# A change to a kernel

A Trainium2 kernel in Tile for eight cores. Each change is traced through the code before it is run; then its result is given, and at the end why.

## The inputs

From the reference program:

~~~python
D_MODEL = 1024
BATCH = 1
SEQ = 1024
DEPTH = 1
ATT_HEAD_DIM = 64
ATT_HEADS = (D_MODEL // 2) // ATT_HEAD_DIM
ATT_W = ATT_HEADS * ATT_HEAD_DIM
IDX_HEADS = 4
IDX_DIM = 64
TOPK_MAX = 256
Q_BLOCK = 128
HG_KDIM = 128
HG_VDIM = 128
HG_HEADS = (D_MODEL // 2) // HG_VDIM
HG_W = HG_HEADS * HG_VDIM
HG_CHUNK = 64
MIX_W = ATT_W + HG_W
D_FF = 4 * D_MODEL
ROPE_THETA = 10000.0
ALPHA = (2.0 * DEPTH) ** 0.25
BETA = (8.0 * DEPTH) ** -0.25
LN_EPS = 1e-5
RMS_EPS = 1e-6
SPLIT_SIZES = (ATT_W, ATT_W, ATT_W,
               IDX_HEADS * IDX_DIM, IDX_DIM, IDX_HEADS,
               HG_HEADS * HG_KDIM, HG_HEADS * HG_KDIM,
               HG_W, HG_W)
N_IN_COLS = sum(SPLIT_SIZES)
kernel_name = "hymba_dsa_hgrn2_deepnorm"
_drawn_inputs = setup_float32
def setup_float32(seed: int = 0) -> dict:
    key = jax.random.key(0)
    ks = jax.random.split(key, 12)
    f32 = jnp.float32
    x = jax.random.normal(ks[0], (BATCH, SEQ, D_MODEL), f32)
    w_in = jax.random.normal(ks[1], (DEPTH, D_MODEL, N_IN_COLS), f32) * D_MODEL ** -0.5
    w_o = jax.random.normal(ks[2], (DEPTH, MIX_W, D_MODEL), f32) * (MIX_W ** -0.5 * BETA)
    lb_logits = jax.random.normal(ks[3], (DEPTH + 1, HG_HEADS, HG_KDIM), f32) * 0.5
    hg_norm_g = 1.0 + 0.02 * jax.random.normal(ks[4], (DEPTH, HG_HEADS, HG_VDIM), f32)
    ln1_g = 1.0 + 0.02 * jax.random.normal(ks[5], (DEPTH, D_MODEL), f32)
    ln1_b = 0.02 * jax.random.normal(ks[6], (DEPTH, D_MODEL), f32)
    w_up = jax.random.normal(ks[7], (DEPTH, D_MODEL, D_FF), f32) * D_MODEL ** -0.5
    w_down = jax.random.normal(ks[8], (DEPTH, D_FF, D_MODEL), f32) * (D_FF ** -0.5 * BETA)
    ln2_g = 1.0 + 0.02 * jax.random.normal(ks[9], (DEPTH, D_MODEL), f32)
    ln2_b = 0.02 * jax.random.normal(ks[10], (DEPTH, D_MODEL), f32)
    return {"x": x, "w_in": w_in, "w_o": w_o, "lb_logits": lb_logits, "hg_norm_g": hg_norm_g,
            "ln1_g": ln1_g, "ln1_b": ln1_b, "w_up": w_up, "w_down": w_down,
            "ln2_g": ln2_g, "ln2_b": ln2_b}
def setup_float32(seed=0):
    import zlib
    import numpy as np
    out = dict(_drawn_inputs(seed))
    spreads = {}
    factors = {}
    for name, (base, spread) in spreads.items():
        noise = np.random.default_rng([zlib.crc32(name.encode()), seed]).standard_normal(out[name].shape)
        drawn = base * np.exp(spread * noise) if base else spread * noise
        out[name] = __import__('jax').numpy.asarray(drawn.astype(out[name].dtype))
    for name, factor in factors.items():
        out[name] = (out[name] * factor).astype(out[name].dtype)
    return out
def setup_inputs():
    return {k: jnp.asarray(v).astype(jnp.bfloat16) for k, v in setup_float32(0).items()}
~~~

## The kernel

This version passes the check below. Parts that the changes do not touch are left out, as marked.

~~~python
import numpy as np
from ml_dtypes import bfloat16 as BFN
import concourse.bass as bass
from concourse import mybir
from concourse.alu_op_type import AluOpType as alu
from concourse.dve_ops import TENSOR_ADD_SAT
AF = mybir.ActivationFunctionType
BF = mybir.dt.bfloat16
F32 = mybir.dt.float32
AX = mybir.AxisListType
ET = mybir.EngineType
ALL = [list(range(8))]
K1, K2 = 7, 7
SB = float(2.0 ** 100)
W2 = 1.25
ALPHA = float(2.0 ** 0.25)
def input_shard_spec():
    return {"x": (None, ("core_a", "core_b", "hbm"), None)}
def _consts():
    pos = np.arange(1024, dtype=np.float32)
    inv = np.power(np.float32(10000.0), -np.arange(32, dtype=np.float32) / np.float32(32))
    ang = pos[:, None] * inv[None, :]
    cos, sin = np.cos(ang), np.sin(ang)
# ... lines 24 to 26 left out
    offs = []
    for n, w in ((K1, 1.0), (K2, W2)):
        for _ in range(n):
            w = w / 2.0
            offs += [-255.5, 0.5 * w, -0.5 * w]
    offs = np.tile(np.array(offs, np.float32), (1024, 1))
    tab = np.concatenate([cos, sin, m, offs], axis=1).astype(np.float32)
    idx = np.arange(1024, dtype=np.float32)
    cm = np.where(idx[None, :] <= pos[:, None], np.float32(0.0), np.float32(-1e18)).astype(BFN)
    tri = (np.arange(128)[:, None] <= np.arange(128)[None, :]).astype(np.float32)
# ... lines 37 to 42 left out
def kernel(tc, ins, outs):
    nc = tc.nc
    V, A, P, T, S = nc.vector, nc.scalar, nc.gpsimd, nc.tensor, nc.sync
    tab_np, cm_np, id_np, misc_np = _consts()
    tab_d = nc.inline_tensor(tab_np, "tabc")
    cm_d = nc.inline_tensor(cm_np, "cmaskc")
# ... lines 49 to 54 left out
    with tc.sbuf_pool(name="wts", bufs=1) as wp, tc.sbuf_pool(name="act", bufs=1) as sp, \
            tc.sbuf_pool(name="rot", bufs=2) as rp, tc.sbuf_pool(name="prb", bufs=3) as ap, \
            tc.tile_pool(name="psb", bufs=2, space=bass.MemoryType.PSUM) as pb, \
            tc.tile_pool(name="psm", bufs=2, space=bass.MemoryType.PSUM) as pm, \
            tc.tile_pool(name="pst", bufs=2, space=bass.MemoryType.PSUM) as pt, \
            tc.manual_schedule(engines={ET.PE, ET.Activation, ET.DVE, ET.Pool, ET.SP}):
        def sync_dep(a, b, why):
            tc.add_manual_dep(a.ins, b.ins.name,
                              mybir.DependencyInfo(mybir.DependencyClass.Sync, mybir.DependencyReason.DATA), reason=why)
        def wload(name, tag, c0, n=512):
            wt = wp.tile([128, 8, n], BF, name=name, tag=tag)
            d = S.dma_start(out=wt[:], in_=w_in[:, :, c0:c0 + n])
            return wt, d
        x_sb = sp.tile([128, 1024], BF, name="x_sb")
        A.dma_start(out=x_sb[:], in_=ins["x"][0])
        idb = sp.tile([128, 128], BF, name="idb")
        A.dma_start(out=idb[:], in_=id_d[:, :])
        w_idx = wp.tile([128, 8, 324], BF, name="w_idx", tag="w_idx")
        A.dma_start(out=w_idx[:], in_=w_in[:, :, 1536:1860])
        pid = S.partition_id()
        A.preload_act_table_set("natural_log_exp_and_others")
        tab = sp.tile([128, 72 + 3 * (K1 + K2)], F32, name="tab")
        S.dma_start(out=tab[:], in_=tab_d[bass.ds(pid * 128, 128), :])
        sm8 = sp.tile([24, 128], BF, name="sm8")
        S.dma_start(out=sm8[0:8, :], in_=ins["lb_logits"].rearrange("l h k -> (l h) k"))
        S.dma_start(out=sm8[8:16, :], in_=ins["ln1_g"][0].rearrange("(k p) -> k p", p=128))
        S.dma_start(out=sm8[16:24, :], in_=ins["ln1_b"][0].rearrange("(k p) -> k p", p=128))
        w_f, _ = wload("w_f", "u3", 2372)
        w_k, _ = wload("w_k", "u0", 512)
        cos, sin, mcol = tab[:, 0:32], tab[:, 32:64], tab[:, 64:72]
        ones = sp.tile([128, 1], BF, name="ones")
        P.memset(ones[:], 1.0)
        t0 = sp.tile([128, 2], F32, name="t0")
        P.memset(t0[:, 0:1], 0.5)
        P.memset(t0[:, 1:2], 0.0)
        epsr = sp.tile([128, 2], F32, name="epsr")
        P.memset(epsr[:, 0:1], 1e-6)
        P.memset(epsr[:, 1:2], 1e-5)
        kx = sp.tile([128, 4, 640], BF, name="kx")
        P.memset(kx[:], 0.0)
        om = sp.tile([128, 8], F32, name="om")
        P.tensor_scalar(out=om[:], in0=mcol, scalar1=-1.0, scalar2=1.0, op0=alu.mult, op1=alu.add)
        def transposes(t, src, n, o=0):
            for i in range(n):
                T.transpose(t[:, o + i, :], src[:, i * 128:(i + 1) * 128], idb[:])
        def tps():
            return pt.tile([128, 8, 128], BF, name="tp")
        warm = sp.tile([128, 512], BF, name="warm", tag="z0")
        V.memset(warm[:], 0.0)
        def warmup(n):
            w_ps = pm.tile([128, 512], F32, name="mm")
            for i in range(n):
                T.matmul(w_ps[:], warm[:, 0:128], warm[:], start=(i == 0), stop=(i == n - 1))
        warmup(6)
        xt_ps = tps()
        transposes(xt_ps, x_sb, 8)
        xT = sp.tile([128, 8, 128], BF, name="xT", tag="xT")
        V.tensor_copy(xT[:], xt_ps[:])
        def rope(eng, dst, src, nh, tmp1, tmp2):
            s4 = src.rearrange("p (h t d) -> p h t d", t=2, d=32)
            a4 = tmp1.rearrange("p (h t d) -> p h t d", t=2, d=32)
            b4 = tmp2.rearrange("p (h t d) -> p h t d", t=2, d=32)
            d4 = dst.rearrange("p (h t d) -> p h t d", t=2, d=32)
            c4 = cos.unsqueeze(1).unsqueeze(1).to_broadcast([128, nh, 2, 32])
            s3 = sin.unsqueeze(1).to_broadcast([128, nh, 32])
            eng.tensor_tensor(out=a4, in0=s4, in1=c4, op=alu.mult)
            eng.tensor_tensor(out=b4[:, :, 0, :], in0=s4[:, :, 1, :], in1=s3, op=alu.mult)
            eng.tensor_tensor(out=b4[:, :, 1, :], in0=s4[:, :, 0, :], in1=s3, op=alu.mult)
            eng.tensor_tensor(out=d4[:, :, 0, :], in0=a4[:, :, 0, :], in1=b4[:, :, 0, :], op=alu.subtract)
            eng.tensor_tensor(out=d4[:, :, 1, :], in0=a4[:, :, 1, :], in1=b4[:, :, 1, :], op=alu.add)
        def proj_rows(w, n=512):
            ps = pm.tile([128, 512], F32, name="mm")
            for k in range(8):
                T.matmul(ps[:, 0:n], xT[:, k, :], w[:, k, :], start=(k == 0), stop=(k == 7))
            return ps
        def proj_cols(w):
            ps = pm.tile([128, 512], F32, name="mm")
            for h in range(4):
                for k in range(8):
                    T.matmul(ps[:, h * 128:(h + 1) * 128], w[:, k, h * 128:(h + 1) * 128], xT[:, k, :],
                             start=(k == 0), stop=(k == 7))
            return ps
        def allgather(dst, src, stream=None, before=None):
            with tc.collective(replica_groups=ALL, shared_outs=[dst], sems=1, stream=stream) as cc:
                (recv,) = cc.sems
                if before:
                    before()
                inc = cc.remote_dma_broadcast_einops(dst, src, remote_sem=recv, repeat="R p f -> S p R f")
                cc.wait_inc(recv, inc, acquire=[dst])
        ix_ps = proj_rows(w_idx, 324)
        ixr = sp.tile([128, 384], BF, name="ixr")
        r1 = sp.tile([128, 320], F32, name="r1", tag="h1")
        r2 = sp.tile([128, 320], F32, name="r2", tag="h2")
        rope(V, ixr[:, 256:320], ix_ps[:, 256:320], 1, r1[:, 256:320], r2[:, 256:320])
        V.tensor_copy(ixr[:, 320:384], ixr[:, 256:320])
        it_ps = tps()
        T.transpose(it_ps[:, 2, :], ixr[:, 256:384], idb[:])
        ik_mine = sp.tile([128, 128], BF, name="ik_mine")
        V.tensor_copy(ik_mine[:], it_ps[:, 2, :])
        ik_all = sp.tile([128, 8, 128], BF, name="ik_all", tag="key")
        allgather(ik_all[:], ik_mine[:])
        rope(V, ixr[:, 0:256], ix_ps[:, 0:256], 4, r1[:, 0:256], r2[:, 0:256])
        iw = sp.tile([128, 4], F32, name="iw")
        V.tensor_copy(iw[:], ix_ps[:, 320:324])
        iq_ps = tps()
        transposes(iq_ps, ixr, 2)
        iqT = sp.tile([128, 2, 128], BF, name="iqT")
        A.copy(iqT[:], iq_ps[:, 0:2, :])
        T.transpose(iq_ps[:, 4, 0:24], sm8[:], idb[0:24, 0:24])
        smT = sp.tile([128, 24], F32, name="smT")
        V.tensor_copy(smT[:], iq_ps[:, 4, 0:24])
        lb = sp.tile([128, 8], F32, name="lb")
        V.tensor_tensor(out=lb[:, 0:4], in0=smT[:, 4:8], in1=smT[:, 0:4], op=alu.subtract)
        A.activation(out=lb[:, 4:8], in_=lb[:, 0:4], func=AF.Exp)
        V.tensor_scalar(out=lb[:, 4:8], in0=lb[:, 4:8], scalar1=1.0, scalar2=None, op0=alu.add)
        V.reciprocal(out=lb[:, 0:4], in_=lb[:, 4:8])
        V.tensor_scalar(out=lb[:, 4:8], in0=lb[:, 0:4], scalar1=-1.0, scalar2=1.0, op0=alu.mult, op1=alu.add)
        f_ps = pm.tile([128, 512], F32, name="mm")
        def f_proj(h, ks):
            for k in ks:
                T.matmul(f_ps[:, h * 128:(h + 1) * 128], w_f[:, k, h * 128:(h + 1) * 128], xT[:, k, :],
                         start=(k == 0), stop=(k == 7))
        acc = sp.tile([128, 1024], F32, name="acc", tag="acc")
        for h in range(4):
            lg = pb.tile([128, 1024], F32, name="big")
            hs = (h % 2) * 64
            for c in range(2):
                mm0 = T.matmul(lg[:, c * 512:(c + 1) * 512], iqT[hs:hs + 64, h // 2, :],
                               ik_all[hs:hs + 64, c * 4:(c + 1) * 4, :], start=True, stop=True)
                if h == 0 and c == 0:
                    cm = sp.tile([128, 1024], BF, name="cm", tag="cm")
                    d = S.dma_start(out=cm[:], in_=cm_d[bass.ds(pid * 128, 128), :])
                    sync_dep(d, mm0, "indexer gather first")
            if h == 0:
                V.tensor_scalar(out=acc[:], in0=lg[:], scalar1=0.0, scalar2=iw[:, 0:1], op0=alu.max, op1=alu.mult)
            else:
                rl = rp.tile([128, 1024], F32, name="rl", tag="rl")
                A.activation(out=rl[:], in_=lg[:], func=AF.Relu)
                V.scalar_tensor_tensor(out=acc[:], in0=rl[:], scalar=iw[:, h:h + 1], in1=acc[:], op0=alu.mult, op1=alu.add)
            if h == 1:
                f_proj(0, range(0, 4))
            if h == 2:
                f_proj(0, range(4, 8))
        for h in range(1, 4):
            f_proj(h, range(8))
        misc = sp.tile([128, 896], BF, name="misc")
        S.dma_start(out=misc[:], in_=misc_d[:, :])
        tri, reset, ahi, alo = misc[:, 0:128], misc[:, 128:640], misc[:, 640:768], misc[:, 768:896]
        w_v, _ = wload("w_v", "u1", 1024)
        w_hq, _ = wload("w_hq", "s0", 1860)
        w_q, _ = wload("w_q", "u2", 0)
        w_i, _ = wload("w_i", "s1", 2884)
        w_g, _ = wload("w_g", "s2", 3396)
        ng = sp.tile([128, 512], BF, name="ng")
        S.dma_start(out=ng[:], in_=ins["hg_norm_g"][0].rearrange("h v -> (h v)").partition_broadcast(128))
        wo_sb = wp.tile([128, 8, 1024], BF, name="wo_sb")
        ea = sp.tile([128, 512], F32, name="ea", tag="h1")
        A.activation(out=ea[:], in_=f_ps[:], func=AF.Relu, bias=40.0)
        A.activation(out=ea[:], in_=ea[:], func=AF.Exp, scale=-1.0, bias=40.0)
        l1 = sp.tile([128, 512], F32, name="l1", tag="h2")
        A.activation(out=l1[:], in_=ea[:], func=AF.Ln, bias=1.0)
        l2 = sp.tile([128, 512], F32, name="l2", tag="h3")
# ... lines 217 to 219 left out
        P.tensor_tensor(out=l2[:], in0=l2[:], in1=l1[:], op=alu.subtract)
        kv_mine = sp.tile([128, 1024], BF, name="kv_mine", tag="kvm")
        hold = {}
        km = sp.tile([128, 512], F32, name="km")
        q1 = sp.tile([128, 512], F32, name="q1", tag="h4")
        q2 = sp.tile([128, 512], F32, name="q2", tag="h5")
        kv_all = sp.tile([128, 8, 1024], BF, name="kv_all", tag="kvall")
        def make_kv():
            k_ps = proj_rows(w_k)
            k_sb = sp.tile([128, 512], F32, name="k_sb", tag="ksb")
            A.copy(k_sb[:], k_ps[:])
            A.activation(out=km[:], in_=l1[:], func=AF.Exp, scale=-1.0)
            v_ps = proj_rows(w_v)
            A.copy(kv_mine[:, 512:1024], v_ps[:])
            k_r = sp.tile([128, 512], BF, name="k_r", tag="kqr")
            rope(P, k_r[:], k_sb[:], 8, q1[:], q2[:])
            P.tensor_scalar(out=km[:], in0=km[:], scalar1=-1.0, scalar2=1.0, op0=alu.mult, op1=alu.add)
            hq_ps = proj_cols(w_hq)
            hold["hq"] = hq = sp.tile([128, 512], F32, name="hq", tag="h1")
            for h in range(4):
                sl = slice(h * 128, (h + 1) * 128)
                A.activation(out=hq[:, sl], in_=hq_ps[:, sl], func=AF.Copy, scale=lb[:, 4 + h:5 + h])
            kt_ps = tps()
            transposes(kt_ps, k_r, 4)
            A.copy(kv_mine[:, 0:512].rearrange("p (a b) -> p a b", a=4), kt_ps[:, 0:4, :])
        allgather(kv_all[:], kv_mine[:], before=make_kv)
        hq = hold["hq"]
        seen = sp.tile([1, 16], BF, name="seen")
        S.dma_start(out=seen[:, 0:8], in_=kv_all[0:1, 0, 0:8])
# ... lines 249 to 251 left out
        q_sb = sp.tile([128, 512], F32, name="q_sb", tag="ksb")
        A.copy(q_sb[:], qp_ps[:])
        cc_ = sp.tile([128, 512], F32, name="cc_", tag="h3b")
        edx = wp.tile([128, 1024], F32, name="edx", tag="w_idx")
        cmx, ed = edx[:, 0:512], edx[:, 512:1024]
        dl = sp.tile([128, 260], F32, name="dl")
        dl_all = sp.tile([128, 8, 260], F32, name="dl_all")
        hv = sp.tile([128, 512], BF, name="hv")
        qd = sp.tile([128, 512], BF, name="qd")
        qb = sp.tile([128, 512], BF, name="qb")
        q_r = sp.tile([128, 512], BF, name="q_r", tag="kqr")
        qT = sp.tile([128, 4, 128], BF, name="qT")
        atm = sp.tile([128, 512], BF, name="atm")
        gn = sp.tile([128, 512], F32, name="gn", tag="h2")
        def stage_scan():
# ... lines 267 to 274 left out
            rr = sp.tile([128, 4, 5], F32, name="rr")
# ... lines 276 to 278 left out
            ee = sp.tile([128, 4, 4, 4], F32, name="ee")
# ... lines 280 to 283 left out
            e0 = sp.tile([128, 4, 4], F32, name="e0")
            A.activation(out=e0[:], in_=rr[:, :, 0:4], func=AF.Exp)
            def make_dl():
                P.tensor_tensor(out=qd[:], in0=hq[:], in1=ed[:], op=alu.mult)
                kf = sp.tile([128, 4, 4, 32], BF, name="kf")
# ... lines 289 to 295 left out
                kfT = sp.tile([128, 4, 128], BF, name="kfT")
                A.copy(kfT[:], kft_ps[:, 0:4, :])
                dl_ps = pm.tile([128, 512], F32, name="mm")
# ... lines 299 to 313 left out
            gsb = sp.tile([128, 512], F32, name="gsb", tag="h1")
            gs = sp.tile([128, 512], F32, name="gs", tag="h3")
# ... lines 316 to 320 left out
            at_ps = pm.tile([128, 512], F32, name="mm")
# ... lines 322 to 327 left out
            P.tensor_tensor(out=gn[:], in0=gs[:], in1=ng[:], op=alu.mult)
        def stage_mask():
            V.tensor_tensor(out=atm[:].rearrange("p (h t) -> p h t", h=4), in0=hold["at"][:].rearrange("p (h t) -> p h t", h=4),
                            in1=tri.unsqueeze(1).to_broadcast([128, 4, 128]), op=alu.mult)
        st = sp.tile([128, 8], F32, name="st")
        am = sp.tile([128, 1024], F32, name="am", tag="am")
        V.tensor_reduce(out=st[:, 0:1], in_=acc[:], axis=AX.X, op=alu.min)
        V.tensor_tensor_reduce(out=am[:], in0=acc[:], in1=cm[:], scale=1.0, scalar=-1e30, op0=alu.add, op1=alu.max, accum_out=st[:, 1:2])
        V.tensor_scalar(out=st[:, 2:3], in0=st[:, 1:2], scalar1=st[:, 0:1], scalar2=1e-18, op0=alu.subtract, op1=alu.max)
        V.tensor_scalar(out=st[:, 3:4], in0=st[:, 2:3], scalar1=1.0 + 2.0 ** -6, scalar2=None, op0=alu.mult)
        V.reciprocal(out=st[:, 4:5], in_=st[:, 3:4])
        key = sp.tile([128, 1024], BF, name="key", tag="key")
        V.tensor_scalar(out=key[:], in0=am[:], scalar1=st[:, 0:1], scalar2=st[:, 4:5], op0=alu.subtract, op1=alu.mult)
        V.tensor_scalar(out=st[:, 5:6], in0=st[:, 0:1], scalar1=st[:, 4:5], scalar2=-1.0, op0=alu.mult, op1=alu.mult)
        A.activation(out=am[:], in_=am[:], func=AF.Identity, scale=st[:, 4:5], bias=st[:, 5:6])
        junk = sp.tile([128, 1024], BF, name="junk", tag="junk")
        cnt = sp.tile([128, K1 + K2 + 1], F32, name="cnt")
        fills = {2: stage_scan, K1 + 4: stage_mask}
        def bisect(tcur, w, n, base):
            for i in range(n):
                w = w / 2.0
                xab = rp.tile([128, 3], F32, name="xab")
                o = 72 + 3 * (base + i)
                V.tensor_scalar(out=xab[:], in0=tab[:, o:o + 3], scalar1=tcur, scalar2=None, op0=alu.add)
                V.tensor_scalar(out=junk[:], in0=key[:], scalar1=tcur, scalar2=None, op0=alu.is_ge, op1=alu.add,
                                accum_out=cnt[:, base + i:base + i + 1])
                tn = rp.tile([128, 1], F32, name="tn")
                V.custom_op(TENSOR_ADD_SAT, out=tn[:], in0=cnt[:, base + i:base + i + 1], in1=xab[:, 0:1], s0=xab[:, 1:2], s1=xab[:, 2:3])
                tcur = tn[:]
                if base + i in fills:
                    fills[base + i]()
            return tcur
        t1 = bisect(t0[:, 0:1], 1.0, K1, 0)
        cen = sp.tile([128, 1], F32, name="cen")
        V.tensor_scalar(out=cen[:], in0=t1, scalar1=-(2.0 ** -10), scalar2=None, op0=alu.add)
        key = sp.tile([128, 1024], BF, name="key2", tag="key2")
        V.tensor_scalar(out=key[:], in0=am[:], scalar1=cen[:], scalar2=128.0, op0=alu.subtract, op1=alu.mult)
        t3 = bisect(t0[:, 1:2], W2, K2, K1)
        wl = W2 / 2.0 ** K2
        st2 = sp.tile([128, 3], F32, name="st2")
        V.tensor_scalar(out=st2[:, 0:1], in0=t3, scalar1=0.5 * wl, scalar2=None, op0=alu.add)
        V.tensor_scalar(out=st2[:, 1:2], in0=t3, scalar1=-0.5 * wl, scalar2=None, op0=alu.add)
        gt = sp.tile([128, 1024], BF, name="gt", tag="key")
        V.tensor_scalar(out=gt[:], in0=key[:], scalar1=st2[:, 0:1], scalar2=None, op0=alu.is_ge, op1=alu.add,
                        accum_out=cnt[:, K1 + K2:K1 + K2 + 1])
        V.tensor_scalar(out=junk[:], in0=key[:], scalar1=st2[:, 1:2], scalar2=None, op0=alu.is_ge)
        eq = sp.tile([128, 1024], BF, name="eq", tag="cm")
        V.tensor_tensor(out=eq[:], in0=junk[:], in1=gt[:], op=alu.subtract)
        V.tensor_scalar(out=st[:, 7:8], in0=cnt[:, K1 + K2:K1 + K2 + 1], scalar1=-1.0, scalar2=256.0, op0=alu.mult, op1=alu.add)
        gts = sp.tile([128, 1024], BF, name="gts", tag="acc")
        A.activation(out=gts[:], in_=gt[:], func=AF.Copy, scale=SB, bias=-SB)
        cum = sp.tile([128, 1024], F32, name="cum", tag="am")
        V.tensor_tensor_scan(out=cum[:], data0=ones[:].to_broadcast([128, 1024]), data1=eq[:], initial=0.0, op0=alu.mult, op1=alu.add)
        mb = sp.tile([128, 1024], BF, name="mb")
        V.scalar_tensor_tensor(out=mb[:], in0=cum[:], scalar=st[:, 7:8], in1=eq[:], op0=alu.is_le, op1=alu.mult)
        V.scalar_tensor_tensor(out=mb[:], in0=mb[:], scalar=SB, in1=gts[:], op0=alu.mult, op1=alu.add)
        g2 = sp.tile([128, 4, 1024], BF, name="g2")
        for i, nme in enumerate(("ln1_g", "ln1_b", "ln2_g", "ln2_b")):
            S.dma_start(out=g2[:, i, :], in_=ins[nme][0].partition_broadcast(128))
        wus, wds = [], []
        slots = [("s3", "u3"), ("u0", "u1"), ("u2", "s0"), ("s1", "s2")]
        def ffn_load(n):
            if n == 4:
                both = sp.tile([128, 8192], BF, name="wx", tag="kvall")
                wu = both[:, 0:4096].rearrange("p (k f) -> p k f", k=8)
                wd = both[:, 4096:8192].rearrange("p (k f) -> p k f", k=4)
            else:
                su, sd = slots[n if n < 4 else n - 5]
                wu = wp.tile([128, 8, 512], BF, name=f"wu{n}", tag=su)[:]
                wd = wp.tile([128, 4, 1024], BF, name=f"wd{n}", tag=sd)[:]
            S.dma_start(out=wu, in_=w_up[:, :, n * 512:(n + 1) * 512])
            S.dma_start(out=wd, in_=w_dn[:, n * 4:(n + 1) * 4])
            wus.append(wu)
            wds.append(wd)
        for n in range(4):
            ffn_load(n)
        mix = sp.tile([128, 1024], BF, name="mix", tag="kvm")
        mixT = sp.tile([128, 4, 128], BF, name="mixT", tag="xT")
        def stage_state():
            dpr = sp.tile([128, 8, 4], F32, name="dpr")
            P.tensor_tensor(out=dpr[:], in0=dl_all[:, :, 256:260], in1=mcol.unsqueeze(2).to_broadcast([128, 8, 4]), op=alu.mult)
            P.tensor_tensor(out=dpr[:], in0=dpr[:], in1=om[:].unsqueeze(2).to_broadcast([128, 8, 4]), op=alu.add)
            wsc = sp.tile([128, 8, 4], F32, name="wsc")
            P.memset(wsc[:, 6, :], 1.0)
            for c in range(5, -1, -1):
                P.tensor_tensor(out=wsc[:, c, :], in0=wsc[:, c + 1, :], in1=dpr[:, c + 1, :], op=alu.mult)
            P.tensor_tensor(out=wsc[:, 0:7, :], in0=wsc[:, 0:7, :], in1=mcol[:, 0:7].unsqueeze(2).to_broadcast([128, 7, 4]), op=alu.mult)
            s_ps = pm.tile([128, 512], F32, name="mm")
            for c in range(7):
                uc = rp.tile([128, 512], BF, name="uc", tag="hr")
                P.tensor_tensor(out=uc[:].rearrange("p (h v) -> p h v", h=4), in0=dl_all[:, c, 0:256].bitcast(BF).rearrange("p (h v) -> p h v", h=4),
                                in1=wsc[:, c, :].unsqueeze(2).to_broadcast([128, 4, 128]), op=alu.mult)
                T.matmul(s_ps[:], idb[:], uc[:], start=(c == 0), stop=(c == 6))
            s_in = sp.tile([128, 512], BF, name="s_in")
            A.copy(s_in[:], s_ps[:])
            ho_ps = pm.tile([128, 512], F32, name="mm")
            for h in range(4):
                sl = slice(h * 128, (h + 1) * 128)
                T.matmul(ho_ps[:, sl], atm[:, sl], hv[:, sl], start=True, stop=False)
                T.matmul(ho_ps[:, sl], qb[:, sl], s_in[:, sl], start=False, stop=True)
            ms = sp.tile([128, 4], F32, name="ms")
            jk = sp.tile([128, 512], BF, name="jk", tag="kqr")
            for h in range(4):
                sl = slice(h * 128, (h + 1) * 128)
                A.activation(out=jk[:, sl], in_=ho_ps[:, sl], func=AF.Square, accum_out=ms[:, h:h + 1])
            A.activation(out=ms[:], in_=ms[:], func=AF.Ln, scale=1.0 / 128, bias=epsr[:, 0:1])
            A.activation(out=ms[:], in_=ms[:], func=AF.Exp, scale=-0.5)
            hraw = sp.tile([128, 512], F32, name="hraw", tag="h5")
            for h in range(4):
                sl = slice(h * 128, (h + 1) * 128)
                A.activation(out=hraw[:, sl], in_=ho_ps[:, sl], func=AF.Copy, scale=ms[:, h:h + 1])
            P.tensor_tensor(out=mix[:, 512:1024], in0=hraw[:], in1=gn[:], op=alu.mult)
        stage_state()
        o_ps = pm.tile([128, 512], F32, name="mm")
        nmx = sp.tile([128, 8], F32, name="nmx")
        smx = sp.tile([128, 8], F32, name="smx")
        rs = sp.tile([128, 8], F32, name="rs")
        pks, pts = {}, {}
        y_ps = None
        def qk(h):
            hs = (h % 2) * 64
            s_ = pb.tile([128, 1024], F32, name="big")
            for c in range(2):
                T.matmul(s_[:, c * 512:(c + 1) * 512], qT[hs:hs + 64, h // 2, :],
                         kv_all[hs:hs + 64, c * 4:(c + 1) * 4, (h // 2) * 128:(h // 2 + 1) * 128], start=True, stop=True)
            sn = rp.tile([128, 1024], F32, name="sn", tag="rl")
            V.tensor_tensor_reduce(out=sn[:], in0=s_[:], in1=mb[:], scale=-0.125, scalar=3e38, op0=alu.add, op1=alu.min,
                                   accum_out=nmx[:, h:h + 1])
            p_ = ap.tile([128, 1024], BF, name="p_")
            A.activation(out=p_[:], in_=sn[:], func=AF.Exp, scale=-1.0, bias=nmx[:, h:h + 1], accum_out=smx[:, h:h + 1])
            pks[h] = p_
        def ptrans(h):
            tp = tps()
            transposes(tp, pks[h], 8)
            pT = rp.tile([128, 8, 128], BF, name="pT")
            if h % 2 == 0:
                V.tensor_copy(pT[:], tp[:])
            else:
                A.copy(pT[:], tp[:])
            pts[h] = pT
        def pv(h):
            for r in range(8):
                T.matmul(o_ps[:, h * 64:(h + 1) * 64], pts[h][:, r, :], kv_all[:, r, 512 + h * 64:512 + (h + 1) * 64],
                         start=(r == 0), stop=(r == 7))
            if h % 2:
                j = h // 2
                V.reciprocal(out=rs[:, h - 1:h + 1], in_=smx[:, h - 1:h + 1])
                V.tensor_tensor(out=mix[:, j * 128:(j + 1) * 128].rearrange("p (h d) -> p h d", h=2),
                                in0=o_ps[:, j * 128:(j + 1) * 128].rearrange("p (h d) -> p h d", h=2),
                                in1=rs[:, h - 1:h + 1].unsqueeze(2).to_broadcast([128, 2, 64]), op=alu.mult)
        def ymm(lhsT, w2, start=False, stop=False):
            for c in range(2):
                T.matmul(y_ps[:, c * 512:(c + 1) * 512], lhsT, w2(c), start=start, stop=stop)
        def wo_k(k):
            return lambda c: wo_sb[:, k, c * 512:(c + 1) * 512]
        mixT_h = sp.tile([128, 4, 128], BF, name="mixT_h", tag="x1T0")
        def mix_chunk(j, eng):
            tp = tps()
            T.transpose(tp[:, 0, :], mix[:, j * 128:(j + 1) * 128], idb[:])
            if eng is V:
                V.tensor_copy(mixT[:, j, :], tp[:, 0, :])
            else:
                A.copy(mixT[:, j, :], tp[:, 0, :])
        mh_ps = None
        for s in range(11):
            if s < 8:
                qk(s)
            if s == 8:
                y_ps = pb.tile([128, 1024], F32, name="big")
                ymm(ahi, lambda c: x_sb[:, c * 512:(c + 1) * 512], start=True)
                ymm(alo, lambda c: x_sb[:, c * 512:(c + 1) * 512])
            if 2 <= s <= 9:
                ptrans(s - 2)
            if s == 6:
# ... lines 502 to 504 left out
            if s == 8:
                for k in range(4, 8):
# ... lines 507 to 509 left out
        for j in range(4):
            mix_chunk(j, V if j == 3 else A)
            ymm(mixT[:, j, :], wo_k(j), stop=(j == 3))
        for n in range(4, 8):
            ffn_load(n)
        def ln_stats(ps):
            bst = rp.tile([128, 2, 6], F32, name="bst")
            for c in range(2):
                V.bn_stats(out=bst[:, c, :], in_=ps[:, c * 512:(c + 1) * 512])
            mv = rp.tile([128, 4], F32, name="mv")
            V.bn_aggr(out=mv[:, 0:2], in_=bst[:])
            V.tensor_scalar(out=mv[:, 3:4], in0=mv[:, 0:1], scalar1=-1.0, scalar2=None, op0=alu.mult)
            A.activation(out=mv[:, 2:3], in_=mv[:, 1:2], func=AF.Ln, bias=epsr[:, 1:2])
            A.activation(out=mv[:, 2:3], in_=mv[:, 2:3], func=AF.Exp, scale=-0.5)
            A.activation(out=mv[:, 3:4], in_=mv[:, 3:4], func=AF.Copy, scale=mv[:, 2:3])
            return mv
        def ln_norm(z, ps, mv):
            A.activation(out=z[0][:], in_=ps[:, 0:512], func=AF.Identity, scale=mv[:, 2:3], bias=mv[:, 3:4])
            V.tensor_scalar(out=z[1][:], in0=ps[:, 512:1024], scalar1=mv[:, 2:3], scalar2=mv[:, 3:4], op0=alu.mult, op1=alu.add)
        mv1 = ln_stats(y_ps)
        z1 = [sp.tile([128, 512], BF, name=f"z1{c}", tag=f"z{c}") for c in range(2)]
        ln_norm(z1, y_ps, mv1)
        x1Ts = []
        for c in (1, 0):
            zt_ps = tps()
            transposes(zt_ps, z1[c], 4)
            xt = sp.tile([128, 4, 128], BF, name=f"x1T{c}", tag=f"x1T{c}")
# ... lines 537 to 543 left out
        x1 = sp.tile([128, 1024], BF, name="x1", tag="key2")
# ... lines 545 to 548 left out
        d_ps = pb.tile([128, 1024], F32, name="big")
        h2s = {}
        def up(n):
            h_ps = pm.tile([128, 512], F32, name="mm")
            for f in range(4):
                for k in range(8):
                    T.matmul(h_ps[:, f * 128:(f + 1) * 128], wus[n][:, k, f * 128:(f + 1) * 128], x1Ts[k // 4][:, k % 4, :],
                             start=(k == 0), stop=(k == 7))
            hr = rp.tile([128, 4, 128], BF, name="hr", tag="hr")
            A.activation(out=hr[:].rearrange("p a b -> p (a b)"), in_=h_ps[:], func=AF.Relu)
            h2 = rp.tile([128, 4, 128], BF, name="h2")
            V.tensor_tensor(out=h2[:], in0=hr[:], in1=hr[:], op=alu.mult)
            h2s[n] = h2
        def down(n):
            for f in range(4):
                for c in range(2):
                    T.matmul(d_ps[:, c * 512:(c + 1) * 512], h2s[n][:, f, :], wds[n][:, f, c * 512:(c + 1) * 512],
                             start=(n == 0 and f == 0), stop=(n == 7 and f == 3))
        up(0)
        for n in range(1, 8):
            up(n)
            down(n - 1)
            if n == 4:
                for a in (ahi, alo):
                    for c in range(2):
                        T.matmul(d_ps[:, c * 512:(c + 1) * 512], a, x1[:, c * 512:(c + 1) * 512], start=False, stop=False)
        down(7)
        mv2 = ln_stats(d_ps)
        z2 = [sp.tile([128, 512], BF, name=f"z2{c}", tag=f"z{c}") for c in range(2)]
        ln_norm(z2, d_ps, mv2)
        yo = sp.tile([128, 1024], BF, name="yo", tag="junk")
# ... lines 580 to 583 left out
        y_all = sp.tile([128, 8, 1024], BF, name="y_all", tag="kvall")
        allgather(y_all[:], yo[:], stream="out")
        S.dma_start(out=outs[0][0].rearrange("(r p) f -> p r f", p=128), in_=y_all[:])
~~~

## The check

Each version is built for the chip and then run in the instruction-level simulator with its race detector on. The run must end, and the outputs must be finite and agree with the reference within bounds. A version can fail by a data race, a semaphore race, a deadlock, NaN or inf, wrong values, a read of memory that it has not written, or a refusal by the build. The simulator fills memory that was never written with NaN and refuses most reads of bytes that still belong to an earlier tile. Tile gives a tile its slot at its first write; tiles of one tag take their slots in the order in which the code first writes them, while other ready work may be reordered; a deadlock over slots is found when the kernel is built.

## Change 1, to the kernel above

~~~diff
--- before.py
+++ after.py
@@ -3,7 +3,6 @@
 import concourse.bass as bass
 from concourse import mybir
 from concourse.alu_op_type import AluOpType as alu
-from concourse.dve_ops import TENSOR_ADD_SAT
 AF = mybir.ActivationFunctionType
 BF = mybir.dt.bfloat16
 F32 = mybir.dt.float32
@@ -24,13 +23,7 @@
     m = np.zeros((1024, 8), np.float32)
     for c in range(8):
         m[c * 128:(c + 1) * 128, :c] = 1.0
-    offs = []
-    for n, w in ((K1, 1.0), (K2, W2)):
-        for _ in range(n):
-            w = w / 2.0
-            offs += [-255.5, 0.5 * w, -0.5 * w]
-    offs = np.tile(np.array(offs, np.float32), (1024, 1))
-    tab = np.concatenate([cos, sin, m, offs], axis=1).astype(np.float32)
+    tab = np.concatenate([cos, sin, m], axis=1).astype(np.float32)
     idx = np.arange(1024, dtype=np.float32)
     cm = np.where(idx[None, :] <= pos[:, None], np.float32(0.0), np.float32(-1e18)).astype(BFN)
     tri = (np.arange(128)[:, None] <= np.arange(128)[None, :]).astype(np.float32)
@@ -73,13 +66,12 @@
         A.dma_start(out=w_idx[:], in_=w_in[:, :, 1536:1860])
         pid = S.partition_id()
         A.preload_act_table_set("natural_log_exp_and_others")
-        tab = sp.tile([128, 72 + 3 * (K1 + K2)], F32, name="tab")
+        tab = sp.tile([128, 72], F32, name="tab")
         S.dma_start(out=tab[:], in_=tab_d[bass.ds(pid * 128, 128), :])
         sm8 = sp.tile([24, 128], BF, name="sm8")
         S.dma_start(out=sm8[0:8, :], in_=ins["lb_logits"].rearrange("l h k -> (l h) k"))
         S.dma_start(out=sm8[8:16, :], in_=ins["ln1_g"][0].rearrange("(k p) -> k p", p=128))
         S.dma_start(out=sm8[16:24, :], in_=ins["ln1_b"][0].rearrange("(k p) -> k p", p=128))
-        w_f, _ = wload("w_f", "u3", 2372)
         w_k, _ = wload("w_k", "u0", 512)
         cos, sin, mcol = tab[:, 0:32], tab[:, 32:64], tab[:, 64:72]
         ones = sp.tile([128, 1], BF, name="ones")
@@ -99,15 +91,19 @@
                 T.transpose(t[:, o + i, :], src[:, i * 128:(i + 1) * 128], idb[:])
         def tps():
             return pt.tile([128, 8, 128], BF, name="tp")
-        warm = sp.tile([128, 512], BF, name="warm", tag="z0")
+        warm = sp.tile([128, 512], BF, name="warm")
         V.memset(warm[:], 0.0)
         def warmup(n):
-            w_ps = pm.tile([128, 512], F32, name="mm")
+            w_ps = pt.tile([128, 512], F32, name="wps", tag="tp")
             for i in range(n):
                 T.matmul(w_ps[:], warm[:, 0:128], warm[:], start=(i == 0), stop=(i == n - 1))
+        ik_all = sp.tile([128, 8, 128], BF, name="ik_all", tag="key")
+        ik_cc = tc.collective(replica_groups=ALL, shared_outs=[ik_all[:]], sems=1)
+        cc = ik_cc.__enter__()
         warmup(6)
         xt_ps = tps()
         transposes(xt_ps, x_sb, 8)
+        warmup(2)
         xT = sp.tile([128, 8, 128], BF, name="xT", tag="xT")
         V.tensor_copy(xT[:], xt_ps[:])
         def rope(eng, dst, src, nh, tmp1, tmp2):
@@ -142,6 +138,7 @@
                 inc = cc.remote_dma_broadcast_einops(dst, src, remote_sem=recv, repeat="R p f -> S p R f")
                 cc.wait_inc(recv, inc, acquire=[dst])
         ix_ps = proj_rows(w_idx, 324)
+        warmup(2)
         ixr = sp.tile([128, 384], BF, name="ixr")
         r1 = sp.tile([128, 320], F32, name="r1", tag="h1")
         r2 = sp.tile([128, 320], F32, name="r2", tag="h2")
@@ -150,9 +147,19 @@
         it_ps = tps()
         T.transpose(it_ps[:, 2, :], ixr[:, 256:384], idb[:])
         ik_mine = sp.tile([128, 128], BF, name="ik_mine")
-        V.tensor_copy(ik_mine[:], it_ps[:, 2, :])
-        ik_all = sp.tile([128, 8, 128], BF, name="ik_all", tag="key")
-        allgather(ik_all[:], ik_mine[:])
+        sent = V.tensor_copy(ik_mine[:], it_ps[:, 2, :])
+        ik_inc = cc.remote_dma_broadcast_einops(ik_all[:], ik_mine[:], remote_sem=cc.sems[0], repeat="R p f -> S p R f")
+        cc.wait_inc(cc.sems[0], ik_inc, acquire=[ik_all[:]])
+        ik_cc.__exit__(None, None, None)
+        w_f, d = wload("w_f", "u3", 2372)
+        sync_dep(d, sent, "indexer gather first")
+        cm = sp.tile([128, 1024], BF, name="cm", tag="cm")
+        S.dma_start(out=cm[:], in_=cm_d[bass.ds(pid * 128, 128), :])
+        k_ps = pm.tile([128, 512], F32, name="mm")
+        def k_proj(ks):
+            for k in ks:
+                T.matmul(k_ps[:], xT[:, k, :], w_k[:, k, :], start=(k == 0), stop=(k == 7))
+        k_proj(range(0, 5))
         rope(V, ixr[:, 0:256], ix_ps[:, 0:256], 4, r1[:, 0:256], r2[:, 0:256])
         iw = sp.tile([128, 4], F32, name="iw")
         V.tensor_copy(iw[:], ix_ps[:, 320:324])
@@ -161,6 +168,7 @@
         iqT = sp.tile([128, 2, 128], BF, name="iqT")
         A.copy(iqT[:], iq_ps[:, 0:2, :])
         T.transpose(iq_ps[:, 4, 0:24], sm8[:], idb[0:24, 0:24])
+        k_proj(range(5, 8))
         smT = sp.tile([128, 24], F32, name="smT")
         V.tensor_copy(smT[:], iq_ps[:, 4, 0:24])
         lb = sp.tile([128, 8], F32, name="lb")
@@ -169,38 +177,39 @@
         V.tensor_scalar(out=lb[:, 4:8], in0=lb[:, 4:8], scalar1=1.0, scalar2=None, op0=alu.add)
         V.reciprocal(out=lb[:, 0:4], in_=lb[:, 4:8])
         V.tensor_scalar(out=lb[:, 4:8], in0=lb[:, 0:4], scalar1=-1.0, scalar2=1.0, op0=alu.mult, op1=alu.add)
-        f_ps = pm.tile([128, 512], F32, name="mm")
-        def f_proj(h, ks):
-            for k in ks:
-                T.matmul(f_ps[:, h * 128:(h + 1) * 128], w_f[:, k, h * 128:(h + 1) * 128], xT[:, k, :],
-                         start=(k == 0), stop=(k == 7))
+        k_r = sp.tile([128, 512], BF, name="k_r", tag="kqr")
+        q1 = sp.tile([128, 512], F32, name="q1", tag="h4")
+        q2 = sp.tile([128, 512], F32, name="q2", tag="h5")
+        rope(V, k_r[:], k_ps[:], 8, q1[:], q2[:])
         acc = sp.tile([128, 1024], F32, name="acc", tag="acc")
-        for h in range(4):
+        rls = {}
+        def logits(h):
             lg = pb.tile([128, 1024], F32, name="big")
             hs = (h % 2) * 64
             for c in range(2):
-                mm0 = T.matmul(lg[:, c * 512:(c + 1) * 512], iqT[hs:hs + 64, h // 2, :],
-                               ik_all[hs:hs + 64, c * 4:(c + 1) * 4, :], start=True, stop=True)
-                if h == 0 and c == 0:
-                    cm = sp.tile([128, 1024], BF, name="cm", tag="cm")
-                    d = S.dma_start(out=cm[:], in_=cm_d[bass.ds(pid * 128, 128), :])
-                    sync_dep(d, mm0, "indexer gather first")
-            if h == 0:
-                V.tensor_scalar(out=acc[:], in0=lg[:], scalar1=0.0, scalar2=iw[:, 0:1], op0=alu.max, op1=alu.mult)
+                T.matmul(lg[:, c * 512:(c + 1) * 512], iqT[hs:hs + 64, h // 2, :],
+                         ik_all[hs:hs + 64, c * 4:(c + 1) * 4, :], start=True, stop=True)
+            if h == 1:
+                V.tensor_scalar(out=acc[:], in0=lg[:], scalar1=0.0, scalar2=iw[:, 1:2], op0=alu.max, op1=alu.mult)
             else:
-                rl = rp.tile([128, 1024], F32, name="rl", tag="rl")
-                A.activation(out=rl[:], in_=lg[:], func=AF.Relu)
-                V.scalar_tensor_tensor(out=acc[:], in0=rl[:], scalar=iw[:, h:h + 1], in1=acc[:], op0=alu.mult, op1=alu.add)
-            if h == 1:
-                f_proj(0, range(0, 4))
-            if h == 2:
-                f_proj(0, range(4, 8))
-        for h in range(1, 4):
-            f_proj(h, range(8))
+                rls[h] = rp.tile([128, 1024], F32, name="rl", tag="rl")
+                A.activation(out=rls[h][:], in_=lg[:], func=AF.Relu)
+        def accumulate(h):
+            V.scalar_tensor_tensor(out=acc[:], in0=rls[h][:], scalar=iw[:, h:h + 1], in1=acc[:], op0=alu.mult, op1=alu.add)
+        logits(0)
+        logits(1)
+        accumulate(0)
+        kt_ps = tps()
+        transposes(kt_ps, k_r, 4)
+        logits(2)
+        accumulate(2)
+        logits(3)
+        accumulate(3)
+        f_ps = proj_cols(w_f)
+        w_v, _ = wload("w_v", "u1", 1024)
         misc = sp.tile([128, 896], BF, name="misc")
         S.dma_start(out=misc[:], in_=misc_d[:, :])
         tri, reset, ahi, alo = misc[:, 0:128], misc[:, 128:640], misc[:, 640:768], misc[:, 768:896]
-        w_v, _ = wload("w_v", "u1", 1024)
         w_hq, _ = wload("w_hq", "s0", 1860)
         w_q, _ = wload("w_q", "u2", 0)
         w_i, _ = wload("w_i", "s1", 2884)
@@ -221,27 +230,18 @@
         kv_mine = sp.tile([128, 1024], BF, name="kv_mine", tag="kvm")
         hold = {}
         km = sp.tile([128, 512], F32, name="km")
-        q1 = sp.tile([128, 512], F32, name="q1", tag="h4")
-        q2 = sp.tile([128, 512], F32, name="q2", tag="h5")
         kv_all = sp.tile([128, 8, 1024], BF, name="kv_all", tag="kvall")
         def make_kv():
-            k_ps = proj_rows(w_k)
-            k_sb = sp.tile([128, 512], F32, name="k_sb", tag="ksb")
-            A.copy(k_sb[:], k_ps[:])
+            A.copy(kv_mine[:, 0:512].rearrange("p (a b) -> p a b", a=4), kt_ps[:, 0:4, :])
             A.activation(out=km[:], in_=l1[:], func=AF.Exp, scale=-1.0)
             v_ps = proj_rows(w_v)
             A.copy(kv_mine[:, 512:1024], v_ps[:])
-            k_r = sp.tile([128, 512], BF, name="k_r", tag="kqr")
-            rope(P, k_r[:], k_sb[:], 8, q1[:], q2[:])
             P.tensor_scalar(out=km[:], in0=km[:], scalar1=-1.0, scalar2=1.0, op0=alu.mult, op1=alu.add)
             hq_ps = proj_cols(w_hq)
             hold["hq"] = hq = sp.tile([128, 512], F32, name="hq", tag="h1")
             for h in range(4):
                 sl = slice(h * 128, (h + 1) * 128)
                 A.activation(out=hq[:, sl], in_=hq_ps[:, sl], func=AF.Copy, scale=lb[:, 4 + h:5 + h])
-            kt_ps = tps()
-            transposes(kt_ps, k_r, 4)
-            A.copy(kv_mine[:, 0:512].rearrange("p (a b) -> p a b", a=4), kt_ps[:, 0:4, :])
         allgather(kv_all[:], kv_mine[:], before=make_kv)
         hq = hold["hq"]
         seen = sp.tile([1, 16], BF, name="seen")
@@ -339,20 +339,20 @@
         key = sp.tile([128, 1024], BF, name="key", tag="key")
         V.tensor_scalar(out=key[:], in0=am[:], scalar1=st[:, 0:1], scalar2=st[:, 4:5], op0=alu.subtract, op1=alu.mult)
         V.tensor_scalar(out=st[:, 5:6], in0=st[:, 0:1], scalar1=st[:, 4:5], scalar2=-1.0, op0=alu.mult, op1=alu.mult)
-        A.activation(out=am[:], in_=am[:], func=AF.Identity, scale=st[:, 4:5], bias=st[:, 5:6])
         junk = sp.tile([128, 1024], BF, name="junk", tag="junk")
         cnt = sp.tile([128, K1 + K2 + 1], F32, name="cnt")
-        fills = {2: stage_scan, K1 + 4: stage_mask}
+        def stage_am():
+            A.activation(out=am[:], in_=am[:], func=AF.Identity, scale=st[:, 4:5], bias=st[:, 5:6])
+        fills = {1: stage_scan, 3: stage_am}
         def bisect(tcur, w, n, base):
             for i in range(n):
                 w = w / 2.0
-                xab = rp.tile([128, 3], F32, name="xab")
-                o = 72 + 3 * (base + i)
-                V.tensor_scalar(out=xab[:], in0=tab[:, o:o + 3], scalar1=tcur, scalar2=None, op0=alu.add)
                 V.tensor_scalar(out=junk[:], in0=key[:], scalar1=tcur, scalar2=None, op0=alu.is_ge, op1=alu.add,
                                 accum_out=cnt[:, base + i:base + i + 1])
+                sg = rp.tile([128, 1], F32, name="sg")
+                V.tensor_scalar(out=sg[:], in0=cnt[:, base + i:base + i + 1], scalar1=256.0, scalar2=w, op0=alu.is_ge, op1=alu.mult)
                 tn = rp.tile([128, 1], F32, name="tn")
-                V.custom_op(TENSOR_ADD_SAT, out=tn[:], in0=cnt[:, base + i:base + i + 1], in1=xab[:, 0:1], s0=xab[:, 1:2], s1=xab[:, 2:3])
+                V.scalar_tensor_tensor(out=tn[:], in0=sg[:], scalar=-0.5 * w, in1=tcur, op0=alu.add, op1=alu.add)
                 tcur = tn[:]
                 if base + i in fills:
                     fills[base + i]()
@@ -415,11 +415,21 @@
             s_ps = pm.tile([128, 512], F32, name="mm")
             for c in range(7):
                 uc = rp.tile([128, 512], BF, name="uc", tag="hr")
-                P.tensor_tensor(out=uc[:].rearrange("p (h v) -> p h v", h=4), in0=dl_all[:, c, 0:256].bitcast(BF).rearrange("p (h v) -> p h v", h=4),
-                                in1=wsc[:, c, :].unsqueeze(2).to_broadcast([128, 4, 128]), op=alu.mult)
+                src = dl_all[:, c, 0:256].bitcast(BF).rearrange("p (h v) -> p h v", h=4)
+                if c % 2 == 0:
+                    P.tensor_tensor(out=uc[:].rearrange("p (h v) -> p h v", h=4), in0=src,
+                                    in1=wsc[:, c, :].unsqueeze(2).to_broadcast([128, 4, 128]), op=alu.mult)
+                else:
+                    for h in range(4):
+                        A.activation(out=uc[:, h * 128:(h + 1) * 128], in_=src[:, h, :], func=AF.Copy, scale=wsc[:, c, h:h + 1])
                 T.matmul(s_ps[:], idb[:], uc[:], start=(c == 0), stop=(c == 6))
+                warmup(2)
+            hold["s_ps"] = s_ps
+        def stage_mask_ho():
+            s_ps = hold["s_ps"]
             s_in = sp.tile([128, 512], BF, name="s_in")
             A.copy(s_in[:], s_ps[:])
+            stage_mask()
             ho_ps = pm.tile([128, 512], F32, name="mm")
             for h in range(4):
                 sl = slice(h * 128, (h + 1) * 128)
@@ -437,8 +447,6 @@
                 sl = slice(h * 128, (h + 1) * 128)
                 A.activation(out=hraw[:, sl], in_=ho_ps[:, sl], func=AF.Copy, scale=ms[:, h:h + 1])
             P.tensor_tensor(out=mix[:, 512:1024], in0=hraw[:], in1=gn[:], op=alu.mult)
-        stage_state()
-        o_ps = pm.tile([128, 512], F32, name="mm")
         nmx = sp.tile([128, 8], F32, name="nmx")
         smx = sp.tile([128, 8], F32, name="smx")
         rs = sp.tile([128, 8], F32, name="rs")
@@ -475,12 +483,13 @@
                 V.tensor_tensor(out=mix[:, j * 128:(j + 1) * 128].rearrange("p (h d) -> p h d", h=2),
                                 in0=o_ps[:, j * 128:(j + 1) * 128].rearrange("p (h d) -> p h d", h=2),
                                 in1=rs[:, h - 1:h + 1].unsqueeze(2).to_broadcast([128, 2, 64]), op=alu.mult)
-        def ymm(lhsT, w2, start=False, stop=False):
-            for c in range(2):
-                T.matmul(y_ps[:, c * 512:(c + 1) * 512], lhsT, w2(c), start=start, stop=stop)
         def wo_k(k):
             return lambda c: wo_sb[:, k, c * 512:(c + 1) * 512]
         mixT_h = sp.tile([128, 4, 128], BF, name="mixT_h", tag="x1T0")
+        ys = []
+        def ymm(lhsT, w2, start=False, stop=False):
+            for c in range(2):
+                T.matmul(ys[c][:, 0:512], lhsT, w2(c), start=start, stop=stop)
         def mix_chunk(j, eng):
             tp = tps()
             T.transpose(tp[:, 0, :], mix[:, j * 128:(j + 1) * 128], idb[:])
@@ -488,34 +497,43 @@
                 V.tensor_copy(mixT[:, j, :], tp[:, 0, :])
             else:
                 A.copy(mixT[:, j, :], tp[:, 0, :])
-        mh_ps = None
+        stage_state()
+        stage_mask_ho()
+        o_ps = pm.tile([128, 512], F32, name="mm")
         for s in range(11):
             if s < 8:
                 qk(s)
-            if s == 8:
-                y_ps = pb.tile([128, 1024], F32, name="big")
-                ymm(ahi, lambda c: x_sb[:, c * 512:(c + 1) * 512], start=True)
-                ymm(alo, lambda c: x_sb[:, c * 512:(c + 1) * 512])
+            if s == 1:
+                warmup(8)
             if 2 <= s <= 9:
                 ptrans(s - 2)
-            if s == 6:
+            if s == 2:
                 mh_ps = tps()
                 transposes(mh_ps, mix[:, 512:1024], 4)
                 A.copy(mixT_h[:], mh_ps[:, 0:4])
             if s == 8:
+                for c in range(2):
+                    y_ = pb.tile([128, 1024], F32, name="yps", tag="big")
+                    ys.append(y_)
+                ymm(ahi, lambda c: x_sb[:, c * 512:(c + 1) * 512], start=True)
+                ymm(alo, lambda c: x_sb[:, c * 512:(c + 1) * 512])
                 for k in range(4, 8):
                     ymm(mixT_h[:, k - 4, :], wo_k(k))
             if s >= 3:
                 pv(s - 3)
-        for j in range(4):
-            mix_chunk(j, V if j == 3 else A)
-            ymm(mixT[:, j, :], wo_k(j), stop=(j == 3))
+            if s >= 5 and s % 2 == 1 and s < 10:
+                mix_chunk((s - 5) // 2, A)
+            if s == 9:
+                for j in range(3):
+                    ymm(mixT[:, j, :], wo_k(j))
+        mix_chunk(3, V)
+        ymm(mixT[:, 3, :], wo_k(3), stop=True)
         for n in range(4, 8):
             ffn_load(n)
         def ln_stats(ps):
             bst = rp.tile([128, 2, 6], F32, name="bst")
             for c in range(2):
-                V.bn_stats(out=bst[:, c, :], in_=ps[:, c * 512:(c + 1) * 512])
+                V.bn_stats(out=bst[:, c, :], in_=ps[c][:, 0:512])
             mv = rp.tile([128, 4], F32, name="mv")
             V.bn_aggr(out=mv[:, 0:2], in_=bst[:])
             V.tensor_scalar(out=mv[:, 3:4], in0=mv[:, 0:1], scalar1=-1.0, scalar2=None, op0=alu.mult)
@@ -524,11 +542,12 @@
             A.activation(out=mv[:, 3:4], in_=mv[:, 3:4], func=AF.Copy, scale=mv[:, 2:3])
             return mv
         def ln_norm(z, ps, mv):
-            A.activation(out=z[0][:], in_=ps[:, 0:512], func=AF.Identity, scale=mv[:, 2:3], bias=mv[:, 3:4])
-            V.tensor_scalar(out=z[1][:], in0=ps[:, 512:1024], scalar1=mv[:, 2:3], scalar2=mv[:, 3:4], op0=alu.mult, op1=alu.add)
-        mv1 = ln_stats(y_ps)
+            A.activation(out=z[0][:], in_=ps[0][:, 0:512], func=AF.Identity, scale=mv[:, 2:3], bias=mv[:, 3:4])
+            V.tensor_scalar(out=z[1][:], in0=ps[1][:, 0:512], scalar1=mv[:, 2:3], scalar2=mv[:, 3:4], op0=alu.mult, op1=alu.add)
+        mv1 = ln_stats(ys)
+        warmup(14)
         z1 = [sp.tile([128, 512], BF, name=f"z1{c}", tag=f"z{c}") for c in range(2)]
-        ln_norm(z1, y_ps, mv1)
+        ln_norm(z1, ys, mv1)
         x1Ts = []
         for c in (1, 0):
             zt_ps = tps()
@@ -541,12 +560,13 @@
                 else:
                     A.activation(out=xt[:, k, :], in_=zt_ps[:, k, :], func=AF.Identity, scale=g_, bias=b_)
             x1Ts.insert(0, xt)
+        warmup(4)
         x1 = sp.tile([128, 1024], BF, name="x1", tag="key2")
         for c in range(2):
             sl = slice(c * 512, (c + 1) * 512)
             V.tensor_tensor(out=x1[:, sl], in0=z1[c][:], in1=g2[:, 0, sl], op=alu.mult)
             V.tensor_tensor(out=x1[:, sl], in0=x1[:, sl], in1=g2[:, 1, sl], op=alu.add)
-        d_ps = pb.tile([128, 1024], F32, name="big")
+        ds = [pb.tile([128, 1024], F32, name="dps", tag="big") for _ in range(2)]
         h2s = {}
         def up(n):
             h_ps = pm.tile([128, 512], F32, name="mm")
@@ -562,7 +582,7 @@
         def down(n):
             for f in range(4):
                 for c in range(2):
-                    T.matmul(d_ps[:, c * 512:(c + 1) * 512], h2s[n][:, f, :], wds[n][:, f, c * 512:(c + 1) * 512],
+                    T.matmul(ds[c][:, 0:512], h2s[n][:, f, :], wds[n][:, f, c * 512:(c + 1) * 512],
                              start=(n == 0 and f == 0), stop=(n == 7 and f == 3))
         up(0)
         for n in range(1, 8):
@@ -571,11 +591,11 @@
             if n == 4:
                 for a in (ahi, alo):
                     for c in range(2):
-                        T.matmul(d_ps[:, c * 512:(c + 1) * 512], a, x1[:, c * 512:(c + 1) * 512], start=False, stop=False)
+                        T.matmul(ds[c][:, 0:512], a, x1[:, c * 512:(c + 1) * 512], start=False, stop=False)
         down(7)
-        mv2 = ln_stats(d_ps)
+        mv2 = ln_stats(ds)
         z2 = [sp.tile([128, 512], BF, name=f"z2{c}", tag=f"z{c}") for c in range(2)]
-        ln_norm(z2, d_ps, mv2)
+        ln_norm(z2, ds, mv2)
         yo = sp.tile([128, 1024], BF, name="yo", tag="junk")
         for c in (1, 0):
             sl = slice(c * 512, (c + 1) * 512)
~~~

### Trace

1. Hunks, in order.
- Import, `offs` and the tail of `tab` go; `tab` becomes [128, 72].
- The `w_f` load (tag `u3`) leaves its place before `w_k`.
- `warm` gets its own tag; `warmup` writes `wps` in tag `tp` instead of `mm`. More warmups follow.
- `ik_all` and its collective open early by `__enter__`, close by `__exit__`.
- The `w_f` load waits on `sent`; `cm` loads next; `k_ps` is projected in two pieces.
- K rope moves to VectorE, straight from PSUM; `q1`, `q2`, `k_r` move up.
- Logits keep the order 0, 1, 2, 3, with `acc` begun by head 1; `kt_ps` is filled early.
- `make_kv` shrinks. Bisection uses `sg`; `stage_am` is a fill; `stage_mask` moves to `stage_mask_ho`.
- `uc` alternates GpSimd and ScalarE.
- `y_ps` and `d_ps` become pairs of `big` tiles; mix chunks move into the loop.

2. Table and bisection. The kept columns are 0:32, 32:64, 64:72, total 72, so `mcol` is whole. Trip 0: w=0.5, `sg` is 0.5 or 0, `tn` = t + 0.25 or t - 0.25. The old clamp of count - 255.5 to ±0.5w gave the same. Trip 6: w=1/128, step ±1/256. The second bisection starts at w=0.625 from `t0[:, 1:2]`=0. `tn` has two slots: trip i+1 writes the other slot while reading trip i; `t1` is read by `cen` before the second bisection writes. Operands are SBUF fp32 and immediates, legal on VectorE.

3. Is `am` rescaled before `key2` reads it? `fills` has 3: `stage_am`, within the first bisection's seven trips, and `key2` is written after. The first `key` reads raw `am` earlier, so the ScalarE write is a tracked write after read. Its place behind `stage_scan` on ScalarE only delays; partly hidden lines of `stage_scan` are traced before it and cannot need the later `key2`.

4. Opening the collective early. `ik_all` is the first tile of tag `key`, so nothing earlier owns those bytes when peers are told it is ready. `cc.remote_dma_broadcast_einops(...)` follows `sent = V.tensor_copy(ik_mine...)`, one `wait_inc` on `cc.sems[0]`, then exit; the next collective opens later. Compute inside an open collective also occurs through `before()` in the kv gather. The semaphore has one increment source and one wait.

5. Does `sync_dep(d, sent, ...)` form a cycle? The earlier call named the later DMA first and the matmul second, so `d` waits on `sent`. `sent` needs `it_ps`, from `w_idx` and x, which are issued on ScalarE's queue, and `tab`, which precedes `w_f` on SP. `w_k` also precedes it. No cycle. `cm` has its first reader at `am`, and `w_f` at `proj_cols(w_f)`, both later.

6. `tp` slots (two banks, 2 KiB each; `wps` is 512×4 = 2048 bytes). Warmup 0, `xt_ps` 1, warmup 0, then a third warmup in a free slot (after the `xT` copy, which the preceding projection already needed), then `it_ps`, `iq_ps` and `kt_ps` in that order. `kt_ps` stays held until the first line of `make_kv`; no printed `tp` user lies between. Warmup tiles have no reader and free when PE finishes them.

7. `mm` slots: `ix_ps` 0, `k_ps` 1, `f_ps` 0 after `iw` is copied, `v_ps` 1 after the V rope, `hq_ps` 0 after the gate's readers. The split k projection starts at k==0 and stops at k==7, and the intervening transposes write a `tp` bank. The Trainium skill's PSUM page says `first_mm` clears bits only in its own bank, so the partial sum survives.

8. K rope: each V instruction has at most one PSUM input (`s4`) beside SBUF cos/sin, which the skill's PSUM rule allows. `k_r` is complete before its transposes.

9. Logits: `logits(0)` puts Relu in `rls[0]`; `logits(1)` writes `acc` with `iw[:, 1:2]`; `accumulate(0)` adds. Head 2 takes the second `rl` slot; head 3 reuses the first, after `accumulate(0)`. All four heads enter once.

10. Does moving `stage_mask` lock `mm`? `at_ps` is now held through `s_ps`. With `at_ps` last in `stage_scan`, `s_ps` takes the other bank and `ho_ps` takes `at_ps`'s after `stage_mask`, coded before it. Lines 322 to 327 are hidden, but the mask needs only finished `at_ps` work and V does not wait on `s_ps`, so even another rotation closes. `o_ps` takes the `s_ps` slot after `s_in`.

11. `uc`: c=0,2,4,6 on GpSimd, 1,3,5 on ScalarE, all SBUF. Slot reuse for c=2 waits on matmul 0, independent of either queue's later work. Odd trips write all four 128-column slices before the matmul. The interleaved warmup writes `tp`, not `s_ps`.

12. Attention loop. At s=5,7,9 chunks 0,1,2 need heads 1, 3, 5; `pv(1)`, `pv(3)`, `pv(5)` ran at s=4, 6, 8. Chunk 3 follows `pv(7)` at s=10. At s=2 `mh_ps` needs `mix[:, 512:1024]`, written in `stage_mask_ho` before; its ScalarE work stands ahead of the exps. `ys[0]` and `ys[1]` take the slots of heads 6 and 7, both issued, whose V readers precede. The three `ymm` at s=9 read `mixT` 0..2, all written.

13. `y` and `d`: each `ys[c]` uses one bank, starts with `ahi`, stops at chunk 3. `ds` takes the slots after `ln_norm`; start is n==0,f==0 per tile, residual in the middle. Unused halves are never read.

14. Space. `warm` adds 1024 bytes, `tab` gives back 168. Visible: wts 5184+65536+16384 = 87104; act about 98600 plus about 1200 in small tiles; rot about 16700; prb 6144: about 209700 of about 212,800. Left-out lines may hold further tiles, so the exact total cannot be formed; the net growth is under 900 bytes.

15. The riskiest new access is the held `at_ps`, closed by `stage_mask()` standing before `ho_ps`. Residual doubt is SBUF space and the hidden lines of `stage_scan`. No certain fault was found; the forecast is that it passes.

Verdict before the run: it passes the check (chance of passing: 83 in 100).

### Result

The version passed the check.

## Why change 1 passed

A near version deadlocked:

~~~text
concourse.bass_interp.DeadlockException: Deadlock detected!
Tile y_all_1456 (needed by I-1458, InstRemoteDMABroadcastHostgenTriggerAnt from kernel.py::134) is waiting for a slot of tag 'kvall' of pool 'act' (bufs=1); all of that tag's slots are held by wx_999.
Tile z10_1038 (needed by I-1040, InstActivation from kernel.py::545) is waiting for a slot of tag 'z0' of pool 'act' (bufs=1); all of that tag's slots are held by warm_146.
Tile wu5_1002 (needed by I-1004, InstDMACopy from kernel.py::398) is waiting for a slot of tag 's3' of pool 'wts' (bufs=1); all of that tag's slots are held by wu0_621.
[cut]
~~~

From that version to this one:

~~~diff
--- before.py
+++ after.py
@@ -92,5 +92,5 @@
         def tps():
             return pt.tile([128, 8, 128], BF, name="tp")
-        warm = sp.tile([128, 512], BF, name="warm", tag="z0")
+        warm = sp.tile([128, 512], BF, name="warm")
         V.memset(warm[:], 0.0)
         def warmup(n):
~~~

`warm` is still read late: `warmup(14)` follows `ln_stats(ys)`, and `warmup(4)` follows the loop that transposes both `z1` tiles. It therefore lives past the first write of `z1[0]`, which `ln_norm` makes into tag `z0`. The line that keeps this sound is `warm = sp.tile([128, 512], BF, name="warm")`: with its own tag, `z1[0]` does not need the bytes of `warm`.

The near version kept `tag="z0"` in a pool with `bufs=1`. Its message names the pair: tile z10_1038, needed by the InstActivation I-1040, waits for tag `z0`, held by warm_146. The cycle follows from the code. That activation waits for `warm` to be released, the release waits for `warmup(4)`, and on TensorE `warmup(4)` stands behind the transposes of `z1[0]`, which wait for the activation. The rule that one tag shares `bufs` slots comes from the tool and shows in the message. The waits of wu5_1002 and y_all_1456 are likely downstream: `wu0` is released only after `up(0)`, which is coded after `warmup(4)`.

In the starting kernel `tag="z0"` was harmless, because its only printed call, `warmup(6)`, came before any `z1` write. A build deadlock leaves no program, and this simulator pass settles nothing about a chip.

The trace in hindsight. One estimate, in step 14, is too low, and step 4 is loosely put: one broadcast call names the semaphore, but all eight senders raise it. Neither touches the verdict. The trace also missed the place that decides the case. Step 1 notes that `warm` "gets its own tag", and step 14 counts its 1024 bytes, but no step asks who reads `warm` last or what that tag change prevents. Step 15 ranks `at_ps` as the riskiest access instead.

Step 14's net growth recounts: 1024 - 168 = 856, under 900. Its total does not: the printed `act` tiles sum to about 100600 bytes, not about 99800, so the printed total is about 210600 rather than 209700, still below about 212,800. Steps 3, 10 and 14 rest partly on left-out lines. The pass settles the open doubt about space and, for the build and this simulator run, the `mm` rotation through `stage_scan`.

To carry over. When a change adds late readers of a tile, find its last reader and check whether a later tile of the same single-slot tag must be written before that reader can run.
